# A change to a kernel

A Trainium2 kernel in raw Bass. Each change is traced through the code before it is run; then its result is given, and at the end why.

## The inputs

From the reference program:

~~~python
D_MODEL = 1024
BATCH = 1
SEQ = 1024
DEPTH = 1
CHUNK = 64
EPS = 1e-6
D_MIX = D_MODEL
SB_HEADS = 8
SB_HEAD_DIM = 64
SB_WIDTH = SB_HEADS * SB_HEAD_DIM
SB_QBLOCK = 128
GDN_HEADS = 4
GDN_HEAD_DIM = 128
GDN_WIDTH = GDN_HEADS * GDN_HEAD_DIM
CONV_WIDTH = 4
SB_QKV_COLS = 3 * SB_WIDTH
GDN_QKV_COLS = 3 * GDN_WIDTH
GDN_GATE_COLS = GDN_WIDTH
IN_COLS = SB_QKV_COLS + GDN_QKV_COLS + GDN_GATE_COLS + 2 * GDN_HEADS
PEER_HEADS = 8
N_KEYS = 128
N_EXPERTS = N_KEYS * N_KEYS
PEER_TOPK = 16
PEER_QDIM = 256
PEER_HALF = PEER_QDIM // 2
PEER_TOKEN_BLOCK = 128
kernel_name = "hybrid_sbattn_gdn_peer_layer"
_drawn_inputs = setup_inputs
def setup_inputs(seed: int = 0) -> dict:
    key = jax.random.key(seed)
    ks = jax.random.split(key, 18)
    f32 = jnp.float32
    nrm = lambda k, shape, sc: jax.random.normal(k, shape, f32) * sc
    dt = jnp.exp(jax.random.uniform(ks[8], (DEPTH, GDN_HEADS), f32, np.log(1e-3), np.log(1e-1)))
    return {
        "x": jax.random.normal(ks[0], (BATCH, SEQ, D_MODEL), f32),
        "norm1_w": 1.0 + nrm(ks[1], (DEPTH, D_MODEL), 0.02),
        "w_in": nrm(ks[2], (DEPTH, D_MODEL, IN_COLS), D_MODEL ** -0.5),
        "sb_q_norm_w": 1.0 + nrm(ks[3], (DEPTH, SB_HEAD_DIM), 0.02),
        "sb_k_norm_w": 1.0 + nrm(ks[4], (DEPTH, SB_HEAD_DIM), 0.02),
        "sb_out_norm_w": 1.0 + nrm(ks[5], (DEPTH, SB_WIDTH), 0.02),
        "gdn_conv_w": nrm(ks[6], (DEPTH, CONV_WIDTH, GDN_QKV_COLS), CONV_WIDTH ** -0.5),
        "gdn_a_log": jnp.log(jax.random.uniform(ks[7], (DEPTH, GDN_HEADS), f32, 1.0, 16.0)),
        "gdn_dt_bias": dt + jnp.log(-jnp.expm1(-dt)),
        "gdn_out_norm_w": 1.0 + nrm(ks[9], (DEPTH, GDN_HEAD_DIM), 0.02),
        "w_out": nrm(ks[10], (DEPTH, D_MIX, D_MODEL), D_MIX ** -0.5),
        "norm2_w": 1.0 + nrm(ks[11], (DEPTH, D_MODEL), 0.02),
        "peer_w_q": nrm(ks[12], (DEPTH, D_MODEL, PEER_HEADS * PEER_QDIM), D_MODEL ** -0.5),
        "peer_sub_keys_1": nrm(ks[13], (DEPTH, PEER_HEADS, N_KEYS, PEER_HALF), PEER_HALF ** -0.5),
        "peer_sub_keys_2": nrm(ks[14], (DEPTH, PEER_HEADS, N_KEYS, PEER_HALF), PEER_HALF ** -0.5),
        "peer_u": nrm(ks[15], (DEPTH, N_EXPERTS, D_MODEL), D_MODEL ** -0.5),
        "peer_v": nrm(ks[16], (DEPTH, N_EXPERTS, D_MODEL), PEER_TOPK ** -0.5),
    }
def setup_inputs(seed=0):
    import zlib
    import numpy as np
    out = dict(_drawn_inputs(seed))
    spreads = {}
    factors = {'sb_q_norm_w': 5.4,
     'sb_k_norm_w': 6.286,
     'sb_out_norm_w': 10.346,
     'gdn_out_norm_w': 15.937,
     'norm2_w': 13.164}
    for name, (base, spread) in spreads.items():
        noise = np.random.default_rng([zlib.crc32(name.encode()), seed]).standard_normal(out[name].shape)
        drawn = base * np.exp(spread * noise) if base else spread * noise
        out[name] = __import__('jax').numpy.asarray(drawn.astype(out[name].dtype))
    for name, factor in factors.items():
        out[name] = (out[name] * factor).astype(out[name].dtype)
    return out
~~~

## The kernel

This version passes the check below. Parts that the changes do not touch are left out, as marked.

~~~python
import math
from contextlib import ExitStack
import concourse.bass as bass
from concourse import mybir
F32 = mybir.dt.float32
BF16 = mybir.dt.bfloat16
U32 = mybir.dt.uint32
ALU = mybir.AluOpType
ACT = mybir.ActivationFunctionType
AX = mybir.AxisListType
P = 128
S, D = 1024, 1024
# ... lines 13 to 15 left out
GH, GD = 4, 128
TAPS = 4
SBW, GW = SBH * SBD, GH * GD
# ... lines 19 to 26 left out
HALF = 512
# ... lines 28 to 45 left out
def conv_count(n):
    return number("gv", n)
# ... lines 48 to 94 left out
    for name, weight, bank in points():
# ... lines 96 to 134 left out
def hybrid_layer_kernel(nc, x, norm1_w, w_in, sb_q_norm_w, sb_k_norm_w, sb_out_norm_w, gdn_conv_w,
# ... lines 136 to 146 left out
    d_gqT = scratch("d_gqT", (NB, P, GH, P))
    d_gkT = scratch("d_gkT", (NB, P, GH, P))
    d_gv = scratch("d_gv", (NB, P, GH, P))
    d_gate = scratch("d_gate", (NB, P, GW))
    d_ab = scratch("d_ab", (NB, P, 2 * GH))
# ... lines 152 to 154 left out
    with ctx:
        def sb(name, shape, dt=F32):
            return ctx.enter_context(nc.sbuf_tensor(name, shape, dt))
        def sem(name):
            return ctx.enter_context(nc.semaphore(name))
        ident = sb("ident", [P, P])
        ones = sb("ones", [P, P])
        later = sb("later", [P, P])
        rest = sb("rest", [P, P])
# ... lines 164 to 171 left out
        a_neg = sb("a_neg", [P, GH])
        dt_b = sb("dt_b", [P, GH])
        w_ab = sb("w_ab", [P, KC, 2 * GH])
# ... lines 175 to 190 left out
        ab_in = sb("ab_in", [P, 2 * GH])
        sm = sb("sm", [P, 192])
        zz = ctx.enter_context(nc.psum_tensor("zz", [P, 2 * HALF], F32))
        rr = ctx.enter_context(nc.psum_tensor("rr", [P, 2 * HALF], F32))
        ox = ctx.enter_context(nc.psum_tensor("ox", [P, 2 * HALF], F32))
        va = ctx.enter_context(nc.psum_tensor("va", [P, 2 * HALF], F32))
        def bank(t, n):
            return t[:, n * HALF:(n + 1) * HALF]
        def heads(ap, h):
            return ap.rearrange("p (h c) -> p h c", h=h)
# ... lines 201 to 219 left out
        mm_bank = [bank(zz, 0)[:, 0:ST], bank(zz, 1)[:, 0:ST]]
        ss_bank = [bank(rr, 0)[:, 0:ST], bank(rr, 1)[:, 0:ST], bank(ox, 0)[:, 0:ST]]
        tr_bank = bank(ox, 1)[:, 0:ST]
        ab_bank = bank(ox, 1)[:, 0:16]
# ... lines 224 to 236 left out
        gqT, gkT, gk, gv, gate = (T(n) for n in range(5))
        subT = heads(T(0, 4), 2 * PH)
        qT, kT_t, v_t = T(5), [T(6), T(22)], [T(7), T(23)]
        x_in = T(5, 2)
        W = 8
        t_xt, t_p = T(W), T(W + 1)
        t_x = [t_xt, T(21)]
        t_dt, t_at, t_qd, t_vb, t_kbg, t_kd = (T(W + n) for n in range(2, 8))
        t_T, t_TT, t_u, t_wT, t_vn = (T(W + n) for n in range(8, 13))
        att_l, att_sp, att_u = [T(W), T(W + 3)], [T(W + 1), T(W + 4)], [T(W + 2), T(W + 5)]
        sq_att, sq_gdn = gate, gk
# ... lines 248 to 251 left out
        n2_diag = heads(T(W + 4, 2), KC)
        hT = T(W + 6, 2)
        pqT = heads(T(W + 8, 4), 2 * PH)
# ... lines 255 to 275 left out
        ex = sm[:, 24:40]
        kbg_w = sm[:, 40:44]
# ... lines 278 to 291 left out
        projected, evacuated, convolved, exp_done = sem("projected"), sem("evacuated"), sem("convolved"), sem("exp_done")
        silu_log, silu_arg = sem("silu_log"), sem("silu_arg")
        silu_done, squared, summed, seeded, normed = (sem("silu_done"), sem("squared"), sem("summed"),
                                                      sem("seeded"), sem("normed"))
        turned, turned_copied = sem("turned"), sem("turned_copied")
        o_stored = [sem(f"o_stored{n}") for n in range(4)]
        tok_stored = [sem(f"tok_stored{n}") for n in range(2)]
        ab_projected, ab_sum, ab_exp, ab_done, ab_stored = (sem("ab_projected"), sem("ab_sum"), sem("ab_exp"), sem("ab_done"),
                                                            sem("ab_stored"))
        wq_landed, wout_early, wout_late = sem("wq_landed"), sem("wout_early"), sem("wout_late")
        gdn_landed, gate_landed = sem("gdn_landed"), sem("gate_landed")
        g_split, g_summed, ex_ready, ex_done = sem("g_split"), sem("g_summed"), sem("ex_ready"), sem("ex_done")
        diags_ready, spread_done, decay_arg, decay_exp = (sem("diags_ready"), sem("spread_done"),
                                                          sem("decay_arg"), sem("decay_exp"))
        qd_exp = sem("qd_exp")
        pairs_done, tt_first = sem("pairs_done"), sem("tt_first")
        x_ready, p_done, p_copied, corr_done, t_ready = (sem("x_ready"), sem("p_done"), sem("p_copied"),
                                                         sem("corr_done"), sem("t_ready"))
        t_corr_done, tt_ready = sem("t_corr_done"), sem("tt_ready")
        start_turned, start_copied = sem("start_turned"), sem("start_copied")
        uw_done, uw_copied = sem("uw_done"), sem("uw_copied")
        ws_done, vn_ready, kv_done, state_ready = sem("ws_done"), sem("vn_ready"), sem("kv_done"), sem("state_ready")
        og_done, og_copied = sem("og_done"), sem("og_copied")
        q_landed = sem("q_landed")
        k_landed = [sem("k_landed0"), sem("k_landed1")]
        vj_landed = [sem("vj_landed0"), sem("vj_landed1")]
        z_done = sem("z_done")
        l_done = sem("l_done")
        sp_done = sem("sp_done")
        z_used = sem("z_used")
        later_done = sem("later_done")
        arg_done = sem("arg_done")
        rest_done = sem("rest_done")
        w_done = sem("w_done")
        pv_done = sem("pv_done")
        o_squared, o_meaned, o_seeded, mix_done = sem("o_squared"), sem("o_meaned"), sem("o_seeded"), sem("mix_done")
        mix_turned, mixT_act, mixT_dve, out_done = sem("mix_turned"), sem("mixT_act"), sem("mixT_dve"), sem("out_done")
        xb_landed, n2_ready = sem("xb_landed"), sem("n2_ready")
        h_done, h_stored, h_squared, h_meaned, h_seeded = (sem("h_done"), sem("h_stored"), sem("h_squared"),
                                                           sem("h_meaned"), sem("h_seeded"))
        hn_done, h_turned, hT_act, hT_dve = sem("hn_done"), sem("h_turned"), sem("hT_act"), sem("hT_dve")
        pq_done, pq_copied, sub_in_b = sem("pq_done"), sem("pq_copied"), sem("sub_in_b")
        sc_done, sc_copied = sem("sc_done"), sem("sc_copied")
        best_shifted, best_exp = sem("best_shifted"), sem("best_exp")
        idx_ready, idx_turned, idxT_ready = sem("idx_ready"), sem("idx_turned"), sem("idxT_ready")
        u_landed = [sem(f"u_landed{k}") for k in range(RU)]
        v_landed = [sem(f"v_landed{k}") for k in range(RV)]
        dotted, v_used, column_done = sem("dotted"), sem("v_used"), sem("column_done")
        gelu_arg, gelu_exp, act_done = sem("gelu_arg"), sem("gelu_exp"), sem("act_done")
        w_turned, w_copied = sem("w_turned"), sem("w_copied")
        h_back, y_done, y_stored = sem("h_back"), sem("y_done"), sem("y_stored")
        n1w = vecs[:, 0:8]
        R_OUT, R_CONV, R_GOUT, R_Q, R_K, R_N2 = 8, 12, 60, 61, 62, 64
        row_loads = [(vec_rows[0:8, :], norm1_w[0].rearrange("(k p) -> k p", p=P)),
                     (vec_rows[R_OUT:R_OUT + 4, :], sb_out_norm_w[0].rearrange("(k p) -> k p", p=P)),
                     (vec_rows[R_CONV:R_CONV + 48, :], gdn_conv_w[0].rearrange("k (c p) -> (k c) p", p=P)),
                     (vec_rows[R_N2:R_N2 + 8, :], norm2_w[0].rearrange("(k p) -> k p", p=P)),
                     (vec_rows[R_GOUT:R_GOUT + 1, :], gdn_out_norm_w[0:1, :]),
                     (vec_rows[R_Q:R_Q + 1, 0:64], sb_q_norm_w[0:1, :]), (vec_rows[R_Q:R_Q + 1, 64:128], sb_q_norm_w[0:1, :]),
                     (vec_rows[R_K:R_K + 1, 0:64], sb_k_norm_w[0:1, :]), (vec_rows[R_K:R_K + 1, 64:128], sb_k_norm_w[0:1, :])]
        pair_loads = [(dt_b[:, :], gdn_dt_bias[0:1, :].to_broadcast([P, GH])),
                      (a_neg[:, :], gdn_a_log[0:1, :].to_broadcast([P, GH]))]
# ... lines 354 to 372 left out
        def _(sp):
# ... lines 374 to 441 left out
            def key_loads(b, j):
# ... lines 443 to 449 left out
                if j >= 2:
                    sp.wait_ge(pv_done, 2 * (t - 1))
                sp.dma_start(v_t[j % 2], d_v[b - j]).then_inc(vj_landed[j % 2], 16)
            def gdn_loads(b):
# ... lines 454 to 456 left out
                for dst, src in ((ab_in[:, :], d_ab), (gkT, d_gkT), (gqT, d_gqT), (gv, d_gv)):
# ... lines 458 to 478 left out
            sp.dma_start(w_ab[:, :, :], w_in[0].rearrange("(k p) n -> p k n", p=P)[:, :, COL_AB:COL_AB + 2 * GH]).then_inc(ab_landed, 16)
# ... lines 480 to 483 left out
            for n, keys in enumerate((peer_sub_keys_1, peer_sub_keys_2)):
                sp.dma_start(heads(sub_in[n], PH), keys[0].rearrange("h k d -> k h d")).then_inc(sub_landed, 16)
# ... lines 486 to 489 left out
            for n in range(2):
                sp.wait_ge(sub_copied, n + 1)
                sp.dma_start(d_subT.rearrange("p (h c) k -> p h c k", c=2)[:, :, n, :],
                             heads(sub_out[n], PH)).then_inc(sub_stored, 16)
# ... lines 494 to 507 left out
                    projection_stored(g)
                    attention_loads(b + 1)
                elif b + 1 < NB:
                    gdn_loads(b + 1)
                    attention_loads(b + 1)
            sp.wait_ge(y_stored, 64 * NB)
        @block.gpsimd
        def _(pool):
            g = nc.gpsimd
            g.memset(ident[:, :], 0.0)
            g.memset(ones[:, :], 1.0)
            g.memset(later[:, :], 1.0)
            g.memset(rest[:, :], 1.0)
            g.memset(visible[:, :], 1.0)
            g.memset(hidden[:, :], NEG)
            g.memset(upto[:, :], 1.0)
            g.memset(levels[:, :, :], 0.0)
            g.memset(mean64[:, :], 1.0 / SBD).then_inc(consts, 1)
            pool.wait_ge(consts, 1)
            for lv in range(6):
                s = 1 << lv
                g.memset(levels[:, lv, :].rearrange("p (a c) -> p a c", c=2 * s)[:, :, s:2 * s], 1.0)
            g.memset(onehot[:, :], 0.0)
            g.iota(iota16[:, :], [[1, TOPK]], base=0, channel_multiplier=0,
                   allow_small_or_imprecise_dtypes=True).then_inc(consts, 1)
            pool.wait_ge(consts, 2)
            def select(m, op, base, pattern, cm, fill=0.0):
# ... lines 535 to 542 stand in the diff
            select(mean64[:, 0:64], ALU.is_ge, 63, [[0, 64]], -1)
            select(mean64[:, 64:128], ALU.is_ge, -64, [[0, 64]], 1)
            for lv in range(6):
                s = 1 << lv
                m = levels[:, lv, :].rearrange("p (a c) -> p a c", c=2 * s)[:, :, s:2 * s]
                last = select(m, ALU.is_ge, 0, [[-2 * s, P // (2 * s)], [0, s]], 1)
            last.then_inc(consts, 1)
            pool.wait_ge(consts, 3)
            g.memset(onehot[:, 31:32], 1.0)
            select(upto[:, 64:128], ALU.is_ge, -64, [[0, 64]], 1)
            for lv in range(6):
                s = 1 << lv
                m = levels[:, lv, :].rearrange("p (a c) -> p a c", c=2 * s)[:, :, s:2 * s]
                last = select(m, ALU.is_ge, s - 1, [[2 * s, P // (2 * s)], [0, s]], -1)
            last.then_inc(consts, 1)
            def gather_u(n):
                b, s = divmod(n, SLOTS)
                if s == 0:
                    pool.wait_ge(idx_ready, b + 1)
                if n >= RU:
                    pool.wait_ge(dotted, n - RU + 1)
                g.indirect_dma_start(u_ring[:, n % RU, :], None, u_rows,
                                     bass.IndirectOffsetOnAxis(idx[b % 2][:, s:s + 1], 0)).then_inc(u_landed[n % RU], 16)
            def gather_v(n):
                b, s = divmod(n, SLOTS)
                if s == 0:
                    pool.wait_ge(idxT_ready, b + 1)
# ... lines 570 to 589 left out
        def _(act):
# ... lines 591 to 593 left out
            def point(*name):
# ... lines 595 to 597 left out
                if i in GELU:
                    act.wait_ge(gelu_arg, GELU[i] + 1)
                    a.activation(gelu_t[:, :], gelu_t[:, :], ACT.Exp, scale=-2.0 * GELU_S).then_inc(gelu_exp, 1)
                if i in TURN:
                    act.wait_ge(w_turned, TURN[i] + 1)
                    a.activation(wT[TURN[i] % 2][:, :], bank(ox, FREE[i])[:, 0:P], ACT.Copy).then_inc(w_copied, 1)
# ... lines 604 to 622 left out
            def columns_to(n):
                while columns[0] < n:
# ... lines 625 to 632 left out
                    a.activation(column[:, m % RC, :], onehot[:, 31 - g:63 - g], ACT.Copy,
                                 scale=wT[b % 2][:, 32 * k + g:32 * k + g + 1]).then_inc(column_done, 1)
            def seed(y, ms, s):
                a.activation(y, ms, ACT.Ln)
                act.drain()
                a.activation(y, y, ACT.Exp, scale=-0.5).then_inc(s, 1)
            def x_squares(g):
# ... lines 640 to 645 left out
                a.activation(y8[:, 0:1], ss8[:, 0:1], ACT.Copy).then_inc(x_squared, 1)
# ... lines 647 to 649 left out
            def x_scale(g):
                act.wait_ge(x_meaned, 2 * g + 2)
                for n in range(SEG):
                    a.activation(x_seg[:, n, :], x_seg[:, n, :], ACT.Copy, scale=r8[:, n:n + 1]).then_inc(x_scaled, 1)
            def x_copies(g):
                if g == 0:
                    act.wait_ge(vecs_ready, 2)
                for n in range(SEG):
                    act.wait_ge(x_turned, SEG * g + n + 1)
                    for k in range(KC):
                        last = a.activation(xT[:, k, n * P:(n + 1) * P], heads(bank(rr if n else zz, k // 4), 4)[:, k % 4, :],
                                            ACT.Copy, scale=n1w[:, k:k + 1])
                    last.then_inc(xT_act, 1)
            def projection(g):
# ... lines 664 to 668 left out
                for n in range(NCH + 9):
                    if n < NCH:
                        act.wait_ge(projected, NCH * g + n + 1)
                        if CH[n][0] in "saz":
                            if n >= 7:
                                act.wait_ge(normed, NCH * g + n - 6)
                            a.activation(s_ring[n % 7], mm_bank[n % 2], ACT.Copy).then_inc(evacuated, 1)
                        else:
# ... lines 677 to 679 left out
                            a.activation(cb[c % 2][:, 3:3 + ST], mm_bank[n % 2], ACT.Copy).then_inc(evacuated, 1)
                    m = n - 1
                    if 0 <= m < NCH and CH[m][0] in "gvz":
# ... lines 683 to 691 left out
                        a.activation(e_ring[c % 2], e_ring[c % 2], ACT.Exp, scale=-1.0)
# ... lines 693 to 710 left out
                    if 0 <= m < NCH and CH[m][0] in "gs":
# ... lines 712 to 716 left out
                        act.drain()
                        a.activation(y_ring[c % 2], y_ring[c % 2], ACT.Exp, scale=-0.5).then_inc(seeded, 1)
                    m = n - 8
                    if 0 <= m < NCH and needs_tokens(m):
                        t = token_count(m) - 1
                        act.wait_ge(turned, TOKS * g + t + 1)
                        if t >= 2:
                            act.wait_ge(tok_stored[t % 2], 16 * ((TOKS // 2) * g + t // 2))
                        a.activation(tok_ring[t % 2], tr_bank, ACT.Copy).then_inc(turned_copied, 1)
                    if n == 2:
                        act.wait_ge(ab_sum, g + 1)
                        a.activation(ab_e, ab_e, ACT.Exp)
                        act.drain()
                        a.activation(ab_e[:, 8:16], ab_e[:, 8:16], ACT.Ln, bias=1.0).then_inc(ab_exp, 1)
                    if g:
                        point("p", g, n)
                act.wait_ge(normed, NCH * (g + 1))
            def w_out_load(k, landed):
                act.dma_start(w_out_c[k], w_out[0][P * k:P * k + P, :]).then_inc(landed, 16)
            def mixing(b):
                t0 = steps_before(b)
                def at(name, k):
                    if b:
                        point(name, b, k)
                at("start", 0)
                act.wait_ge(ex_ready, b + 1)
# ... lines 743 to 753 stand in the diff
                for lv in range(1, 6):
                    act.wait_ge(p_done, 5 * b + lv)
                    a.activation(t_p, bank(zz, 0), ACT.Copy).then_inc(p_copied, 1)
                    at("level", lv - 1)
                act.wait_ge(uw_done, b + 1)
                if b % SEG == 0:
                    for n in range(4):
                        act.wait_ge(o_stored[n], 16 * stores_before(NCH, n) * (b // SEG + 1))
                a.activation(t_u, bank(rr, 1), ACT.Copy)
                a.activation(t_wT, bank(ox, 1), ACT.Copy).then_inc(uw_copied, 1)
                at("state", 0)
                at("state", 1)
                act.wait_ge(og_done, b + 1)
                if b >= 2:
                    act.wait_ge(dotted, SLOTS * (b - 1))
                a.activation(hn_t[b % 2][:, 512:1024], bank(ox, 0), ACT.Copy).then_inc(og_copied, 1)
                act.drain()
                a.activation(sq_gdn, hn_t[b % 2][:, 512:1024], ACT.Square).then_inc(o_squared, 1)
                for k in range(W_EARLY - 1):
                    w_out_load(k, wout_early)
                for j in range(b + 1):
                    t = t0 + j
                    for hg in range(2):
                        act.wait_ge(z_done, 2 * t + hg + 1)
                        a.activation(att_l[hg], bank(zz, hg), ACT.Abs)
                        act.drain()
# ... lines 780 to 785 stand in the diff
                        w_out_load(W_EARLY - 1, wout_early)
                    at("key", j)
                    for hg in range(2):
                        act.wait_ge(arg_done, 2 * t + hg + 1)
                        a.activation(att_u[hg], att_u[hg], ACT.Exp).then_inc(w_done, 1)
                act.wait_ge(pv_done, 2 * (t0 + b + 1))
                for k in range(W_EARLY, KC):
                    w_out_load(k, wout_late)
                act.wait_ge(o_meaned, 3 * b + 2)
                a.activation(sq_att, bank(ox, 0), ACT.Square).then_inc(o_squared, 1)
                at("mix", 0)
                act.wait_ge(o_meaned, 3 * b + 3)
                seed(y12[:, 0:8], ms12[:, 0:8], o_seeded)
                act.wait_ge(mix_turned, b + 1)
                for k in range(4):
                    last = a.activation(mixT[:, k * P:(k + 1) * P], bank(rr, 0)[:, k * P:(k + 1) * P], ACT.Copy,
                                        scale=vecs[:, R_OUT + k:R_OUT + k + 1])
                last.then_inc(mixT_act, 1)
                at("out", 0)
                at("out", 1)
                if b == 0:
                    act.wait_ge(wq_landed, 16)
                    for k in range(KC):
                        a.activation(w_q_sb[:, k, :], w_q_sb[:, k, :], ACT.Copy, scale=vecs[:, R_N2 + k:R_N2 + k + 1])
                act.wait_ge(out_done, b + 1)
                for k in range(KC):
                    last = a.activation(n2_diag[:, k, :], ident[:, :], ACT.Copy, scale=vecs[:, R_N2 + k:R_N2 + k + 1])
                last.then_inc(n2_ready, 1)
                act.wait_ge(h_turned, 2 * b + 1)
                a.activation(hT[:, 0:512], bank(rr, 0), ACT.Copy).then_inc(hT_act, 1)
                a.activation(hn_t[b % 2][:, :], h_sb, ACT.Square, accum_out=ssh)
                act.drain()
                a.activation(yh, ssh, ACT.Copy).then_inc(h_squared, 1)
# ... lines 819 to 821 left out
                def scores_of(q):
                    act.wait_ge(sc_done, 4 * b + q + 1)
                    a.activation(sc[:, 2 * q:2 * q + 2, :, :],
                                 bank(zz if q < 2 else rr, q % 2).rearrange("p (h c k) -> p h c k", h=2, c=2),
                                 ACT.Copy, scale=rh).then_inc(sc_copied, 1)
                for q in range(4):
# ... lines 828 to 833 left out
                    a.activation(pqT[:, 4 * q:4 * q + 4, :], heads(bank(zz if q < 2 else rr, q % 2), 4),
                                 ACT.Copy).then_inc(pq_copied, 1)
# ... lines 836 to 857 left out
                a.activation(idxT[b % 3][:, :], bank(zz, 1)[:, 0:P], ACT.Copy).then_inc(idxT_ready, 1)
# ... lines 859 to 864 left out
            for n in range(2):
                act.wait_ge(sub_turned, n + 1)
                a.activation(sub_out[n], (rr, zz)[n][:, :], ACT.Copy).then_inc(sub_copied, 1)
# ... lines 868 to 876 left out
        def _(dve):
# ... lines 878 to 896 left out
            def spread(ap, h, n):
                return ap.unsqueeze(2).to_broadcast([P, h, n])
            def every(ap, h):
                return ap.unsqueeze(1).to_broadcast([P, h, ap.shape[1]])
            def newton(r, y, ms, a):
# ... lines 902 to 905 left out
                v.scalar_tensor_tensor(r, a, -3.0, y, ALU.add, ALU.mult)
                dve.drain()
            def one_over_one_plus(e):
                v.tensor_scalar(e, e, 1.0, BIG, ALU.add, ALU.min)
# ... lines 910 to 920 left out
            def x_mean(g):
                dve.wait_ge(x_squared, g + 1)
                v.tensor_scalar(ms8, ss8, 1.0 / D, EPS, ALU.mult, ALU.add).then_inc(x_meaned, 1)
# ... lines 924 to 937 left out
            def ab_first(g):
# ... lines 939 to 941 left out
                v.tensor_tensor(ab_y3, ab3[:, :, 0:4], every(dt_b[:, :], SEG), ALU.add)
# ... lines 943 to 945 left out
            def ab_second(g):
                dve.wait_ge(ab_exp, g + 1)
                one_over_one_plus(ab_e[:, 0:8])
                v.scalar_tensor_tensor(ab_o3[:, :, 0:4], ab_y3, 0.0, ab_e3, ALU.max, ALU.add)
# ... lines 950 to 953 left out
            def projection(g):
                for n in range(NCH + 9):
# ... lines 956 to 959 left out
                    if n < NCH and CH[n][0] in "gv":
# ... lines 961 to 967 left out
                        for k in (2, 1, 0):
                            dve.drain()
                            last = v.scalar_tensor_tensor(s_ring[n % 7], cb[c % 2][:, k:k + ST], vecs[:, w[k]:w[k] + 1],
                                                          s_ring[n % 7], ALU.mult, ALU.add)
                        last.then_inc(convolved, 1)
                    m = n - 1
                    if 0 <= m < NCH and CH[m][0] in "gvz":
                        c = silu_count(m) - 1
                        dve.wait_ge(silu_log, SILUS * g + c + 1)
                        v.scalar_tensor_tensor(e_ring[c % 2], s_ring[m % 7], 0.0, e_ring[c % 2], ALU.min,
                                               ALU.subtract).then_inc(silu_arg, 1)
# ... lines 979 to 984 left out
                    if 0 <= m < NCH:
                        kind, ck = CH[m]
                        if kind in "gs":
# ... lines 988 to 993 left out
                            v.scalar_tensor_tensor(t1, ss_bank[c % 3], EPS, t0, ALU.add, ALU.mult)
                            dve.drain()
                            v.scalar_tensor_tensor(t0, t1, -3.0, y, ALU.add, ALU.mult)
                            scale = (vecs[:, R_Q + ck // 4:R_Q + ck // 4 + 1] if kind == "s"
                                     else -0.5 * (GD ** -0.5 if ck < GH else 1.0))
# ... lines 999 to 1005 left out
                        if kind in "gs":
                            v.scalar_tensor_tensor(o_ring[m % 4], s_ring[m % 7], scale, t0, ALU.mult, ALU.mult).then_inc(normed, 1)
# ... lines 1008 to 1012 left out
            def mixing(b):
                t0 = steps_before(b)
                beta = ab_in[:, GH:2 * GH]
                mix = hn_t[b % 2][:, :]
                def at(name, k):
                    if b:
                        point(name, b, k)
                def midway(share):
                    if b:
                        between(share)
                g_next = segment_before(b + 1) if b + 1 < NB else None
                dve.wait_ge(gdn_landed, 64 * (b + 1))
                v.tensor_copy(g_sel[0:64, 0:4], ab_in[0:64, 0:4])
                v.tensor_copy(g_sel[64:128, 4:8], ab_in[64:128, 0:4]).then_inc(g_split, 1)
                if b == 0:
                    v.memset(state, 0.0)
                at("start", 0)
                dve.wait_ge(g_summed, b + 1)
                v.tensor_copy(ex_in[:, 0:4], bank(ox, 1)[:, 0:4])
                v.tensor_copy(ex_in[:, 8:16], bank(ox, 1)[:, 4:12])
                dve.drain()
                v.tensor_tensor(ex_in[0:64, 4:8], ex_in[0:64, 8:12], ex_in[0:64, 0:4], ALU.subtract)
                v.tensor_tensor(ex_in[64:128, 4:8], ex_in[64:128, 12:16], ex_in[64:128, 0:4], ALU.subtract).then_inc(ex_ready, 1)
                v.tensor_tensor(heads(t_xt, 4), every(ident[:, :], 4), spread(ex_in[:, 0:4], 4, P), ALU.mult)
                v.tensor_tensor(heads(t_p, 4), every(ident[:, :], 4), spread(beta, 4, P), ALU.mult).then_inc(diags_ready, 1)
                at("start", 1)
                dve.wait_ge(qd_exp, b + 1)
# ... lines 1040 to 1052 stand in the diff
                v.tensor_tensor(t_qd, t_qd, gqT, ALU.mult)
                dve.drain()
                v.tensor_tensor(t_at, t_dt, bank(zz, 1), ALU.mult)
                dve.drain()
                dve.wait_ge(pairs_done, b + 1)
                v.tensor_tensor(t_at, t_at, bank(rr, 0), ALU.mult)
                v.tensor_tensor(t_dt, t_dt, bank(rr, 1), ALU.mult)
                dve.drain()
                v.tensor_tensor(heads(t_xt, 4), heads(t_at, 4), every(levels[:, 0, :], 4), ALU.mult)
                dve.drain()
                v.tensor_tensor(heads(t_TT, 4), every(ident[:, :], 4), heads(t_xt, 4), ALU.subtract).then_inc(tt_first, 1)
                def level(lv):
                    v.tensor_tensor(heads(t_x[lv % 2], 4), heads(t_at, 4), every(levels[:, lv, :], 4), ALU.mult).then_inc(x_ready, 1)
                level(1)
                at("start", 2)
                for lv in range(1, 6):
                    if lv < 5:
                        if lv > 1:
                            dve.wait_ge(corr_done, 5 * b + lv - 1)
                        else:
                            dve.wait_ge(start_turned, 2 * b + 2)
                        level(lv + 1)
                        dve.wait_ge(t_corr_done, 4 * b + lv)
                        v.tensor_tensor(t_T, t_T, bank(zz, 1), ALU.subtract).then_inc(t_ready, 1)
                    dve.wait_ge(corr_done, 5 * b + lv)
                    v.tensor_tensor(t_TT, t_TT, bank(rr, 0), ALU.subtract).then_inc(tt_ready, 1)
                    at("level", lv - 1)
                dve.wait_ge(uw_copied, b + 1)
                if b % SEG == 0:
                    for n in range(2):
                        dve.wait_ge(tok_stored[n], 16 * (TOKS // 2) * (b // SEG + 1))
                for c in range(2):
                    r = slice(64 * c, 64 * c + 64)
                    dve.wait_ge(ws_done, 2 * b + c + 1)
                    v.tensor_tensor(t_vn[r, :], t_u[r, :], bank(zz, 0)[r, :], ALU.subtract).then_inc(vn_ready, 1)
                    dve.drain()
                    dve.wait_ge(kv_done, 2 * b + c + 1)
                    for h in range(GH):
                        last = v.scalar_tensor_tensor(heads(state, 4)[:, h, :], heads(state, 4)[:, h, :],
                                                      ex[:, 8 + 4 * c + h:9 + 4 * c + h], heads(bank(zz, 1), 4)[:, h, :],
                                                      ALU.mult, ALU.add)
                    last.then_inc(state_ready, 1)
                    at("state", c)
                for j in range(b + 1):
                    t, first = t0 + j, j == 0
                    for hg in range(2):
                        dve.wait_ge(l_done, 2 * t + hg + 1)
                        if j:
                            dve.wait_ge(rest_done, 2 * (t - b) - 1 + hg)
                        sp = v.scalar_tensor_tensor(att_sp[hg], bank(zz, hg), 0.0, att_l[hg], ALU.max, ALU.add)
                        if first:
# ... lines 1104 to 1113 stand in the diff
                        dve.drain()
                        v.tensor_scalar(ms12[:, 8:12], ss12[:, 8:12], 1.0 / GD, EPS, ALU.mult, ALU.add).then_inc(o_meaned, 1)
# ... lines 1116 to 1121 stand in the diff
                            dve.drain()
                            arg = v.tensor_tensor(heads(att_u[hg], 4), heads(att_u[hg], 4), every(hidden[:, :], 4), ALU.add)
                        arg.then_inc(arg_done, 1)
                    if first:
                        dve.wait_ge(o_seeded, 2 * b + 1)
                        newton(r12[:, 8:12], y12[:, 8:12], ms12[:, 8:12], a12[:, 8:12])
                        v.tensor_tensor(heads(mix[:, 512:1024], GH), heads(mix[:, 512:1024], GH), spread(r12[:, 8:12], GH, GD),
                                        ALU.mult)
                        dve.drain()
                        dve.wait_ge(gate_landed, 16 * (b + 1))
                        v.tensor_tensor(mix[:, 512:1024], mix[:, 512:1024], gate, ALU.mult).then_inc(o_meaned, 1)
                    at("key", j)
                at("mix", 0)
                dve.wait_ge(o_squared, 2 * b + 2)
                v.tensor_reduce(ss12[:, 0:8], heads(sq_att, SBH), AX.X, ALU.add)
                dve.drain()
                v.tensor_scalar(ms12[:, 0:8], ss12[:, 0:8], 1.0 / SBD, EPS, ALU.mult, ALU.add).then_inc(o_meaned, 1)
                dve.wait_ge(o_seeded, 2 * b + 2)
                newton(r12[:, 0:8], y12[:, 0:8], ms12[:, 0:8], a12[:, 0:8])
                v.tensor_tensor(heads(mix[:, 0:512], SBH), heads(bank(ox, 0), SBH), spread(r12[:, 0:8], SBH, SBD),
                                ALU.mult).then_inc(mix_done, 1)
                dve.wait_ge(mix_turned, b + 1)
                v.tensor_scalar(mixT[:, 512:1024], bank(rr, 1), vecs[:, R_GOUT:R_GOUT + 1], None, ALU.mult).then_inc(mixT_dve, 1)
                at("out", 0)
                at("out", 1)
                dve.wait_ge(xb_landed, 16 * (b + 1))
                dve.wait_ge(out_done, b + 1)
                v.tensor_tensor(h_sb, zz[:, :], x_in, ALU.add).then_inc(h_done, 1)
# ... lines 1150 to 1152 left out
                v.tensor_scalar(msh, ssh, 1.0 / D, EPS, ALU.mult, ALU.add).then_inc(h_meaned, 1)
# ... lines 1154 to 1158 left out
                v.scalar_tensor_tensor(mix, h_sb, rh, ox[:, :], ALU.mult, ALU.mult).then_inc(hn_done, 1)
# ... lines 1160 to 1187 left out
                for part, ranks, n in ((cand_a, slice(0, 4), TOPK), (cand_b, slice(4, TOPK), 4)):
                    shape = [P, PH, part.shape[2], n]
                    v.tensor_tensor(part, top_v[:, :, 0, ranks].unsqueeze(3).to_broadcast(shape),
                                    top_v[:, :, 1, 0:n].unsqueeze(2).to_broadcast(shape), ALU.add)
# ... lines 1192 to 1219 left out
                v.tensor_tensor(best, best, spread(gsum, PH, TOPK), ALU.subtract).then_inc(best_shifted, 1)
# ... lines 1221 to 1223 left out
                v.scalar_tensor_tensor(i_f, i_f, -12.0, idx_f, ALU.add, ALU.max)
                dve.drain()
                def ranked(rank, c, e):
                    v.tensor_tensor(hot, heads(rank, PH).unsqueeze(3).to_broadcast([P, PH, TOPK, TOPK]),
# ... lines 1228 to 1231 left out
                    v.tensor_reduce(e, hot, AX.X, ALU.add)
                v.tensor_scalar(idx_f, i_f, 4.0, 48.0, ALU.mult, ALU.add)
# ... lines 1234 to 1236 left out
                v.tensor_tensor(at_f, at_f, idx_f, ALU.subtract)
# ... lines 1238 to 1242 left out
                v.scalar_tensor_tensor(idx[b % 2][:, :].rearrange("p (h k) -> p h k", h=PH), e1, float(NK), e2,
                                       ALU.mult, ALU.add)
                v.scalar_tensor_tensor(ci_f, e1, float(NK), e2, ALU.mult, ALU.add).then_inc(idx_ready, 1)
                dve.wait_ge(best_exp, b + 1)
                v.tensor_reduce(gsum, best, AX.X, ALU.add)
# ... lines 1248 to 1250 left out
                v.tensor_tensor(gates[b % 2][:, :].rearrange("p (h k) -> p h k", h=PH), best, spread(gsum, PH, TOPK),
                                ALU.mult).then_inc(gates_done, 1)
                at("top", 4)
            def weights(b):
# ... lines 1255 to 1257 left out
                v.tensor_scalar(gelu_t[:, :], gelu_t[:, :], GELU_C, 1.0, ALU.mult, ALU.add)
# ... lines 1259 to 1269 left out
            def add_rows(b):
                dve.wait_ge(h_back, 64 * (b + 1))
                dve.wait_ge(v_used, SLOTS * (b + 1))
                v.tensor_tensor(y_buf[:, :], va[:, :], y_buf[:, :], ALU.add).then_inc(y_done, 1)
# ... lines 1274 to 1288 left out
        def _(pe):
            t_ = nc.tensor
            summed_v, here, unread = [0], [-1], []
            def point(*name):
# ... lines 1293 to 1296 left out
                if i in TURN:
# ... lines 1298 to 1301 left out
                    turn(bank(ox, FREE[i]), act_w, 1).then_inc(w_turned, 1)
# ... lines 1303 to 1330 left out
            def four(dst, lhs, rhs):
                for h in range(GH):
                    last = mm(heads(dst, 4)[:, h, :], heads(lhs, 4)[:, h, :], heads(rhs, 4)[:, h, :])
                return last
            def x_turns(g):
                for n in range(SEG):
                    pe.wait_ge(x_scaled, SEG * g + n + 1)
                    turn((rr if n else zz)[:, :], x_seg[:, n, :], KC).then_inc(x_turned, 1)
# ... lines 1339 to 1385 left out
            def mixing(b):
# ... lines 1387 to 1395 left out
                mm(bank(ox, 1)[:, 0:4], upto[:, :], ab_in[:, 0:4])
                mm(bank(ox, 1)[:, 4:12], ones[:, :], g_sel).then_inc(g_summed, 1)
                at("start", 0)
                pe.wait_ge(diags_ready, b + 1)
                mm(bank(zz, 0), ones[:, :], t_xt)
                mm(bank(zz, 1), ones[:, :], t_p).then_inc(spread_done, 1)
                turn(bank(ox, 1), gkT, GH).then_inc(start_turned, 1)
# ... lines 1403 to 1407 left out
                turn(bank(ox, 1), t_TT, 4).then_inc(start_turned, 1)
                at("start", 2)
                for lv in range(1, 6):
# ... lines 1411 to 1415 left out
                    four(bank(zz, 0), t_x[lv % 2], t_T).then_inc(p_done, 1)
# ... lines 1417 to 1420 left out
                    if lv < 5:
                        four(bank(zz, 1), t_TT, t_p).then_inc(t_corr_done, 1)
# ... lines 1423 to 1425 left out
                four(bank(rr, 1), t_TT, t_vb)
                four(bank(ox, 1), t_kbg, t_TT).then_inc(uw_done, 1)
                og = bank(ox, 0)
                weights_read()
                pe.wait_ge(uw_copied, b + 1)
                for c in range(2):
                    r = slice(64 * c, 64 * c + 64)
                    if c:
                        pe.wait_ge(state_ready, 2 * b + 1)
                    for h in range(GH):
                        last = mm(heads(bank(zz, 0), 4)[r, h, :], heads(t_wT, 4)[:, h, r], heads(state, 4)[:, h, :])
                    last.then_inc(ws_done, 1)
                    for h in range(GH):
                        mm(heads(og, 4)[r, h, :], heads(t_qd, 4)[:, h, r], heads(state, 4)[:, h, :], h == 0, False)
                    pe.wait_ge(vn_ready, 2 * b + c + 1)
                    for h in range(GH):
                        last = mm(heads(bank(zz, 1), 4)[:, h, :], heads(t_kd, 4)[r, h, :], heads(t_vn, 4)[r, h, :])
                    last.then_inc(kv_done, 1)
                    at("state", c)
                for h in range(GH):
                    last = mm(heads(og, 4)[:, h, :], heads(t_dt, 4)[:, h, :], heads(t_vn, 4)[:, h, :], False, h == GH - 1)
                last.then_inc(og_done, 1)
                pe.wait_ge(state_ready, 2 * b + 2)
                pe.wait_ge(og_copied, b + 1)
                def scores(j):
                    t = t0 + j
                    pe.wait_ge(k_landed[j % 2], 16 * (loads_before(b, j % 2) + j // 2 + 1))
                    for hg in range(2):
                        if t:
                            pe.wait_ge(z_used, 2 * t - 1 + hg)
                        r = slice(64 * hg, 64 * hg + 64)
                        for h in range(4):
                            last = mm(heads(bank(zz, hg), 4)[:, h, :], heads(kT_t[j % 2], 4)[r, h, :], heads(qT, 4)[r, h, :])
                        last.then_inc(z_done, 1)
                pe.wait_ge(q_landed, 16 * (b + 1))
                scores(0)
                midway(0.3)
                for j in range(b + 1):
                    t, first = t0 + j, j == 0
                    for hg in range(2):
                        pe.wait_ge(sp_done, 2 * t + hg + 1)
                        mm(bank(rr, hg), later[:, :], att_sp[hg], first, True).then_inc(later_done, 1)
                    midway(0.7)
                    if j < b:
                        scores(j + 1)
                        for hg in range(2):
                            pe.wait_ge(arg_done, 2 * t + hg + 1)
                            mm(bank(rr, hg), rest[:, :], att_sp[hg], False, True).then_inc(rest_done, 1)
                    at("key", j)
                    for hg in range(2):
                        pe.wait_ge(vj_landed[j % 2], 16 * (loads_before(b, j % 2) + j // 2 + 1))
                        pe.wait_ge(w_done, 2 * t + hg + 1)
                        for h in range(4):
                            c = (2 * h + hg) * SBD
                            last = mm(bank(ox, 0)[:, c:c + SBD], heads(att_u[hg], 4)[:, h, :], v_t[j % 2][:, c:c + SBD],
                                      first and hg == 0 and h == 0, False)
                        last.then_inc(pv_done, 1)
                at("mix", 0)
                pe.wait_ge(mix_done, b + 1)
# ... lines 1485 to 1488 left out
                for n in range(2):
                    for k in range(KC):
                        if n == 0 and k == W_EARLY:
                            pe.wait_ge(wout_late, 16 * (KC - W_EARLY) * (b + 1))
                        last = mm(bank(zz, n), mixT[:, k * P:(k + 1) * P], w_out_c[k][:, n * HALF:(n + 1) * HALF],
# ... lines 1494 to 1501 left out
                for k in range(KC):
                    last = mm(heads(bank(ox, k // 4), 4)[:, k % 4, :], ones[:, :], n2_diag[:, k, :])
# ... lines 1504 to 1507 left out
                pair = (zz, rr)
                def scores_of(q):
                    pe.wait_ge(pq_copied, 4 * b + q + 1)
                    for c in range(4):
                        last = mm(heads(bank(pair[q // 2], q % 2), 4)[:, c, :], pqT[:, 4 * q + c, :], subT[:, 4 * q + c, :])
                    last.then_inc(sc_done, 1)
                for q in range(4):
# ... lines 1515 to 1518 left out
                    for c in range(4):
                        col = (4 * q + c) * P
                        for k in range(KC):
                            last = mm(heads(bank(pair[q // 2], q % 2), 4)[:, c, :], w_q_sb[:, k, col:col + P],
# ... lines 1523 to 1542 left out
                turn(bank(zz, 1), idx_f, 1).then_inc(idx_turned, 1)
# ... lines 1544 to 1550 left out
            for n in range(2):
                turn((rr, zz)[n][:, :], sub_in[n], PH).then_inc(sub_turned, 1)
# ... lines 1553 to 1577 left out
~~~

## The check

Each version is built for the chip and then run in the instruction-level simulator with its race detector on. The run must end, and the outputs must be finite and agree with the reference within bounds. A version can fail by a data race, a semaphore race, a deadlock, NaN or inf, wrong values, a read of memory that it has not written, or a refusal by the build. The simulator fills memory that was never written with NaN and refuses most reads of bytes that still belong to an earlier tile. The race detector takes semaphore waits and drains, with what follows from them, as order. Queue order serves between TensorE's matmuls and transposes, except in the row-tile case below; on another engine it does not order a compute instruction's write after an earlier compute instruction's read, whatever the distance. It also counts as data races, when nothing orders them, two engines on one PSUM bank and 32-partition quadrant, reads included; two matmuls from different row tiles of one tiling mode into one bank and quadrant; and two Pool instructions in which different Q7 cores both read or both write the same 16 partitions, the cores being counted from each operand's start partition. A wait on an engine's compute instruction covers its earlier compute instructions. Most reads of SBUF or PSUM bytes last written under another tensor's name are refused, padding included.

## Change 1, to the kernel above

~~~diff
--- before.py
+++ after.py
@@ -535,8 +535,8 @@
                 return g.affine_select(out=m, in_=m, compare_op=op, fill=fill, base=base, pattern=pattern,
                                        channel_multiplier=cm)
             select(ident[:, :], ALU.not_equal, 0, [[-1, P]], 1, 1.0)
-            select(later[:, :], ALU.is_gt, 0, [[-1, P]], 1)
-            select(rest[:, :], ALU.is_ge, 0, [[1, P]], -1)
+            select(later[:, :], ALU.is_ge, 0, [[-1, P]], 1)
+            select(rest[:, :], ALU.is_gt, 0, [[1, P]], -1)
             select(visible[:, :], ALU.is_gt, 0, [[1, P]], -1)
             select(hidden[:, :], ALU.is_ge, 0, [[-1, P]], 1)
             select(upto[:, :], ALU.is_ge, 0, [[1, P]], -1)
@@ -743,11 +743,20 @@
                 a.activation(ex, ex_in, ACT.Exp).then_inc(ex_done, 1)
                 act.wait_ge(spread_done, b + 1)
                 a.activation(t_qd, bank(zz, 0), ACT.Exp).then_inc(qd_exp, 1)
-                act.wait_ge(start_turned, 2 * b + 1)
-                a.activation(gk, bank(ox, 1), ACT.Copy).then_inc(start_copied, 1)
                 at("start", 1)
                 act.wait_ge(decay_arg, b + 1)
                 a.activation(t_dt, t_dt, ACT.Exp).then_inc(decay_exp, 1)
+                beta = ab_in[:, GH:2 * GH]
+                for h in range(GH):
+                    a.activation(kbg_w[:, h:h + 1], ex[:, h:h + 1], ACT.Copy, scale=beta[:, h:h + 1])
+                    a.activation(heads(t_vb, 4)[:, h, :], heads(gv, 4)[:, h, :], ACT.Copy, scale=beta[:, h:h + 1])
+                act.drain()
+                act.wait_ge(start_turned, 2 * b + 1)
+                for h in range(GH):
+                    a.activation(heads(t_kd, 4)[:, h, :], heads(bank(ox, 1), 4)[:, h, :], ACT.Copy, scale=ex[:, 4 + h:5 + h])
+                    last = a.activation(heads(t_kbg, 4)[:, h, :], heads(bank(ox, 1), 4)[:, h, :], ACT.Copy,
+                                        scale=kbg_w[:, h:h + 1])
+                last.then_inc(start_copied, 1)
                 act.wait_ge(start_turned, 2 * b + 2)
                 a.activation(t_T, bank(ox, 1), ACT.Copy).then_inc(start_copied, 1)
                 at("start", 2)
@@ -780,6 +789,9 @@
                         a.activation(att_l[hg], att_l[hg], ACT.Exp, scale=-1.0)
                         act.drain()
                         a.activation(att_l[hg], att_l[hg], ACT.Ln, bias=1.0).then_inc(l_done, 1)
+                        if t:
+                            act.wait_ge(pv_done, 2 * t - 1 + hg)
+                        a.activation(att_u[hg], bank(zz, hg), ACT.Copy).then_inc(z_used, 1)
                     if j == 0:
                         act.wait_ge(o_meaned, 3 * b + 1)
                         seed(y12[:, 8:12], ms12[:, 8:12], o_seeded)
@@ -1040,13 +1052,6 @@
                 v.tensor_tensor(heads(t_dt, 4), heads(bank(zz, 0), 4), spread(ex_in[:, 0:4], 4, P), ALU.subtract)
                 dve.drain()
                 v.tensor_scalar(t_dt, t_dt, 0.0, None, ALU.min).then_inc(decay_arg, 1)
-                dve.wait_ge(ex_done, b + 1)
-                v.tensor_tensor(kbg_w, beta, ex[:, 0:4], ALU.mult)
-                v.tensor_tensor(heads(t_vb, 4), heads(gv, 4), spread(beta, 4, P), ALU.mult)
-                dve.wait_ge(start_copied, 2 * b + 1)
-                v.tensor_tensor(heads(t_kd, 4), heads(gk, 4), spread(ex[:, 4:8], 4, P), ALU.mult)
-                dve.drain()
-                v.tensor_tensor(heads(t_kbg, 4), heads(gk, 4), spread(kbg_w, 4, P), ALU.mult)
                 midway(0.5)
                 dve.wait_ge(decay_exp, b + 1)
                 v.tensor_tensor(heads(t_dt, 4), heads(t_dt, 4), every(upto[:, :], 4), ALU.mult)
@@ -1104,10 +1109,6 @@
                             dve.drain()
                             sp = v.tensor_tensor(heads(att_sp[hg], 4), heads(att_sp[hg], 4), every(visible[:, :], 4), ALU.mult)
                         sp.then_inc(sp_done, 1)
-                        if t:
-                            dve.wait_ge(pv_done, 2 * t - 1 + hg)
-                        v.scalar_tensor_tensor(att_u[hg], bank(zz, hg), 0.0, att_l[hg], ALU.min,
-                                               ALU.subtract).then_inc(z_used, 1)
                     if first:
                         dve.wait_ge(o_squared, 2 * b + 1)
                         v.tensor_reduce(ss12[:, 8:12], heads(sq_gdn, GH), AX.X, ALU.add)
@@ -1116,6 +1117,7 @@
                     midway(0.5)
                     for hg in range(2):
                         dve.drain()
+                        dve.wait_ge(z_used, 2 * t + hg + 1)
                         dve.wait_ge(later_done, 2 * t + hg + 1)
                         arg = v.tensor_tensor(att_u[hg], att_u[hg], bank(rr, hg), ALU.subtract)
                         if first:
~~~

### Trace

1. Hunks in order.
- Pool masks: `later` goes from `is_gt` to `is_ge`, and `rest` from `is_ge` to `is_gt`.
- ACT start section: the `gk` copy of `bank(ox, 1)` goes. ACT now writes `kbg_w`, `t_vb`, `t_kd` and `t_kbg`, with `start_copied` incremented on the last of them. `at("start", 1)` now stands before the `start_turned` wait.
- ACT attention loop: a wait on `pv_done`, then a Copy of `bank(zz, hg)` into `att_u[hg]`, incrementing `z_used`.
- DVE start section: four products and the waits on `ex_done` and `start_copied` go.
- DVE attention loop: the `att_u` write, its `pv_done` wait and its `z_used` increment go.
- DVE argument loop: a wait on `z_used` 2t+hg+1 is added.

2. Masks. Does the algebra still hold? The old argument was min(z,0) - l - sum over strictly later keys of sp, where l = ln(1+exp(-|z|)) and sp = max(z,0)+l. Since min(z,0) - l = z - sp, the argument equals z minus the sum that includes the key itself. `later` now keeps p - i >= 0 on the [k', k] operand, which includes the key. `rest` keeps i - p > 0, the exact complement, so `later` plus `rest` still adds the whole tile to rr. On the diagonal tile `visible` zeroes sp where k >= q, and `hidden` adds NEG at those same places. The value of NEG is left out; visible places do not need it. The algebra agrees.

3. Start section, reads by ACT. `ex` is written by `a.activation(ex, ex_in, ACT.Exp)` and later read as a scale. Between them ACT waits for `decay_arg`. DVE reaches it after `dve.wait_ge(qd_exp, b + 1)`, and `qd_exp` sits on an ACT instruction after the `ex` write, so that wait covers `ex`. `kbg_w` is written, then `act.drain()`, then read. `beta` and `gv` came with `gdn_landed`, which DVE waited for before `ex_ready`, and ACT waited for `ex_ready`. Copy with a [P,1] scale from PSUM to SBUF is legal for ScalarE.

4. Start section, counts. `start_copied` is incremented once for the four heads, then once for `t_T`: 2b+1 and 2b+2 as before. For b=0 the values are 1 and 2. t_kd = gkT turned × `ex[:, 4+h]`, and t_kbg = the same × beta × `ex[:, h]`, matching the removed products. DVE later reads `ex[:, 8:16]` after `uw_copied`, an ACT instruction that follows the `ex` write, so the lost `ex_done` wait is covered there.

5. Start section, order of points. ACT's `at("start", 1)` now precedes the increment of `start_copied` to 2b+1. If PE waits on that value before its own point, a turn there could lock the two for b >= 1. Lines 1403 to 1407 are left out, so this stays undecided. At b=0 `at` does nothing, so block 0 cannot meet it.

6. `z_used` towards PE. `scores(j+1)` overwrites `bank(zz, hg)` after waiting z_used 2t'-1+hg with t'=t+1, that is 2t+1 for hg=0 and 2t+2 for hg=1. ACT issues hg=0 then hg=1, so the counts fit. DVE also reads zz for `sp`. PE has already waited `sp_done` 2t+1 and 2t+2 for the `later` matmuls before reaching `scores(j + 1)`, so the overwrite is safe from that reader too.

7. `att_u` towards its readers. DVE waits z_used 2t+hg+1 before subtracting. The old tile's PE reader is covered by ACT's `pv_done` wait: at t=1, hg=0 it waits 1, at hg=1 it waits 2, each the previous pv of that hg. PE issues pv of step t-1 without needing anything from ACT at step t, as its `w_done` wait is for t-1. For step t-1 with `scores(j+1)` before it, PE needs z_used of t-1 and arg_done of t-1, both produced earlier. No cycle appears.

8. Now the two readers of zz. ACT at t=0, hg=0 runs:
`a.activation(att_l[hg], att_l[hg], ACT.Ln, bias=1.0).then_inc(l_done, 1)`
`a.activation(att_u[hg], bank(zz, hg), ACT.Copy).then_inc(z_used, 1)`
With t=0 the `if t:` wait is absent. DVE runs `dve.wait_ge(l_done, 2 * t + hg + 1)`, here 1, then
`sp = v.scalar_tensor_tensor(att_sp[hg], bank(zz, hg), 0.0, att_l[hg], ALU.max, ALU.add)`.
Does anything order ACT's Copy and DVE's sp read? The `l_done` increment is on the Ln, before the Copy, so DVE's wait does not cover the Copy. ACT waits for no `sp_done` before the Copy. The DVE wait on `z_used` comes only in the later argument loop, after the sp read. So once l_done is 1, both engines read bank 0 of zz over all 128 partitions with no order between them.

9. Does a read against a read count? The check names "reads included", and the Trainium skill's PSUM page says ScalarE-read with VectorE-read on one bank and quadrant raises the collision error and mostly returns wrong data. In the old code both zz reads after `l_done` were on DVE, and ACT's only read, the Abs, lay before `l_done`.

10. Other trips. At t=0, hg=1 the same pair stands on bank 1 of zz. At a middle trip, b=3, j=1, t=7 (if `steps_before(3)` is 6), ACT waits pv_done 13, and DVE waits a `rest_done` value; both are PE increments from step 6 and neither orders the step-7 reads. On the last trip of block 7 it is the same. Every step has the unordered pair.

11. Weighing. The mask algebra, the counts and the start-section dependencies hold as far as printed; a deadlock at a later block's `at("start", 1)` is conceivable but needs unseen lines and b >= 1. The unordered reads of `bank(zz, hg)` by ScalarE and VectorE exist already at b=0, t=0 on every schedule, so the detector should report them first. The forecast is a data race in the form of a PSUM bank conflict.

Verdict before the run: it fails with a data race (chance of passing: 3 in 100).

### Result

The version failed with a data race.

~~~text
PsumBankConflict: PSUM bank conflict (core 0): DVE READ(zz) and the earlier Activation READ(zz) both use PSUM bank 0, partitions 0-31, and nothing orders them: the earlier instruction is Activation instruction #210 and engine DVE is only synchronized with Activation instructions through #209.
Prior Instruction I-9466 : ACT Activation out=[dt.float32@work_set+5120:[[12288, 128], [1, 512]]] in=[dt.float32@zz_set:[[1024, 128], [1, 512]], 0, 1, 0] func=ActivationFunctionType.Copy  update:S[z_used]++1
Current Instruction I-14881 : DVE TensorScalarPtr wait:S[l_done]>=1 out=[dt.float32@work_set+4608:[[12288, 128], [1, 512]]] in=[dt.float32@zz_set:[[1024, 128], [1, 512]], 0, dt.float32@work_set+4096:[[12288, 128], [1, 512]]] op0=AluOpType.max reverse0=False op1=AluOpType.add reverse1=False apply_transpose=False is_tensor_scalar_addr=False is_scalar_tensor_tensor=True is_tensor_tensor_scan=False negate_second_output=False 
~~~

## Trying a fix

Step 8 found it: Activation instruction #210 is the Copy of `bank(zz, 0)` into `att_u[0]`, and DVE's `sp` read holds only `l_done` >= 1, covering #209. Moving DVE's `z_used` wait ahead of `sp` orders both banks and still protects the subtraction.

~~~diff
--- before.py
+++ after.py
@@ -1105,4 +1105,5 @@
                         if j:
                             dve.wait_ge(rest_done, 2 * (t - b) - 1 + hg)
+                        dve.wait_ge(z_used, 2 * t + hg + 1)
                         sp = v.scalar_tensor_tensor(att_sp[hg], bank(zz, hg), 0.0, att_l[hg], ALU.max, ALU.add)
                         if first:
@@ -1118,5 +1119,4 @@
                     for hg in range(2):
                         dve.drain()
-                        dve.wait_ge(z_used, 2 * t + hg + 1)
                         dve.wait_ge(later_done, 2 * t + hg + 1)
                         arg = v.tensor_tensor(att_u[hg], att_u[hg], bank(rr, hg), ALU.subtract)
~~~

The wait puts each ScalarE Copy before the VectorE read of the same bank. ScalarE's own wait needs only the previous step's `pv_done`, which PE issues before the current `later` matmuls, so no cycle arises. Remaining risks are earlier changes: `at("start", 1)` may lock against left-out PE lines, `gdn_loads` may not cover ScalarE's read of `gv`, and a small NEG might no longer mask positive z. These are conceivable but less likely than a pass. Chance of passing: 75 in 100.

The patched version passed the check.

The run confirms that the wait ahead of `sp` orders both reads and locks nothing in the simulator; the patched version was not run on a chip. It cures the fault with the wait only moved. It gives up the overlap of the Copy and the `sp` read, which was the fault itself. By the printed lines, putting the Copy and its `pv_done` wait before the Ln, under `l_done`, would order the two reads as well. The forecast's doubts about the `start` point, `gdn_loads` and NEG rested on left-out lines. No run tested those hunks alone.

## Why change 1 failed

The rule, from the check's text and the message: two engines that access one PSUM bank and 32-partition quadrant need an order between them, reads included.

In the kernel before the change both zz reads after `l_done` were on DVE, and ACT's Abs preceded that increment.

A chip would be harmed when the reads overlap: ScalarE-read against VectorE-read raises `PSUM_COLLISION`, with mostly wrong data, as step 9 takes from the Trainium skill.

The trace in hindsight. Step 8 decided it; step 9 supplied the rule. Recounted: step 10's `pv_done` 13 is 2·7−1, and its unstated `rest_done` value at hg=0 is 2·(7−3)−1 = 7, both from step 6. Step 5 rested on left-out lines about `at("start", 1)`; the patched version keeps that order and completes, so no deadlock arises there in the simulator. Step 2's mask algebra also stands in the patched version, which agrees with the reference within the bounds, though step 2 could not see the value of `NEG`.

To carry over. When a PSUM read moves to another engine, check that it is ordered against every access by another engine to that bank and quadrant, reads as well as writes. An increment placed on an instruction before the new read does not cover it.
